# A change to a kernel

A Trainium2 kernel in Tile. Each change is traced through the code before it is run; then its result is given, and at the end why.

## The inputs

From the reference program:

~~~python
D_MODEL = 1024
BATCH = 1
SEQ = 256
DEPTH = 2
DEC_BATCH = 8
DEC_SEQ = 8
PAST_LEN = 1024
PAGE_SIZE = 128
MIX_W = D_MODEL
SSD_W = MIX_W // 2
SSD_HD = 64
SSD_H = SSD_W // SSD_HD
SSD_N = 128
SSD_G = 2
SSD_CONV = 4
SSD_CHUNK = 128
SSD_CONV_DIM = SSD_W + 2 * SSD_G * SSD_N
POOL_W = MIX_W // 4
POOL_WINDOWS = (2, 4, 8, 16)
POOL_GC = POOL_W // len(POOL_WINDOWS)
POOL_KEEP = max(POOL_WINDOWS) - 1
NSA_W = MIX_W // 4
NSA_HD = 64
NSA_H = NSA_W // NSA_HD
CMP_STRIDE = 16
CMP_LEN = 2 * CMP_STRIDE
CMP_HID = 2 * NSA_HD
SLC_BLOCK = 64
N_SELECT = 16
WINDOW = 512
Q_BLOCK = 128
ROPE_DIM = NSA_HD // 4
ROPE_THETA = 500000.0
D_FF = 4 * D_MODEL
FFN_CONV = 3
RMS_EPS = 1e-6
OFF_Z = SSD_W
OFF_XBC = OFF_Z + SSD_CONV_DIM
OFF_DT = OFF_XBC + SSD_H
OFF_POOL = OFF_DT + POOL_W
OFF_Q = OFF_POOL + NSA_W
OFF_KV = OFF_Q + 6 * NSA_HD
IN_W = OFF_KV + 3 * NSA_H
IN_SPLITS = (OFF_Z, OFF_XBC, OFF_DT, OFF_POOL, OFF_Q, OFF_KV)
kernel_name = 'hymba_ssd_pool_nsa_decode_step'
~~~

## The kernel

This version passes the check below. Parts that the changes do not touch are left out, as marked.

~~~python
import numpy as np
D, T, L = 1024, 320, 2
TOK = [(0, 128), (128, 128), (256, 64)]
NEG = -1.0e30
EPS = 1e-6
_o = 0
for _n, _w in (("ID", 128), ("ONE", 128), ("TRI", 128), ("TRIU", 128), ("TRIS", 64), ("TRIUS", 64), ("GM", 128), ("SEL", 256), ("REP", 192),
               ("CAU", 128), ("CMP", 32), ("HS", 12), ("NEW", 8), ("WOLD", 8), ("COS", 24), ("SIN", 24), ("RW", 2),
               ("IC", 32), ("J1", 14), ("BM", 4)):
    globals()["C_" + _n] = _o
    _o += _w
NCST = _o
# ... lines 13 to 29 left out
    same = q[:, None] // 8 == q[None] // 8
# ... lines 31 to 41 left out
    for qt in range(2):
# ... lines 43 to 61 left out
def prep(a):
    cc = np.ascontiguousarray
    A = {}
# ... lines 65 to 67 left out
    vec, wg, wd, wna, wnb, w1, w2, pw = [], [], [], [], [], [], [], []
    for l in range(L):
# ... lines 70 to 92 left out
        for q in range(8):
            for i in range(4):
                d = np.asarray(a['ffn_w_down'][l])[512 * q:512 * q + 512, 256 * i:256 * i + 256]
                dn.append(d.reshape(4, 128, 256).transpose(1, 0, 2).reshape(128, 1024))
        wg.append(np.stack(g))
        wd.append(np.stack(dn))
        n = lambda w: w.reshape(8, 128, -1).transpose(1, 0, 2)
        wna.append(n(np.concatenate([wi[:, 1800:2056], wi[:, 2440:2452], wi[:, 1536:1544]], 1)))
        wnb.append(n(wi[:, 2056:2440]))
        pk = lambda w, k: np.asarray(w).reshape(16, 2, 64, k).transpose(1, 2, 0, 3).reshape(128, 16 * k)
        w1.append(np.stack([pk(a['nsa_w1_k'][l], 128), pk(a['nsa_w1_v'][l], 128)]))
# ... lines 104 to 107 left out
        w2.append(np.concatenate([np.asarray(a['nsa_w2_k'][l]), np.asarray(a['nsa_w2_v'][l]),
                                  pk(a['nsa_pe_k'][l], 1), pk(a['nsa_pe_v'][l], 1), bd.reshape(128, 256)], 1))
    A["wd"] = cc(np.stack(wd))
    A["vec"], A["wg"], A["wna"], A["wnb"] = cc(np.stack(vec)), cc(np.stack(wg)), cc(np.stack(wna)), cc(np.stack(wnb))
    A["w1"], A["w2"] = cc(np.stack(w1)), cc(np.stack(w2))
    c = np.asarray(a['cache_nsa_kv'])
    A["ccmp"] = cc(c.reshape(L, 80, 64, 2, 4, 64)[:, :, :, :, :2].transpose(0, 1, 3, 5, 2, 4).reshape(L, 80, 128, 128))
    ks = c[:, :, :, 2].reshape(L, 80, 2, 64, 64).transpose(0, 1, 2, 4, 3).reshape(L, 80, 128, 64)
    A["cslc"] = cc(np.concatenate([ks, c[:, :, :, 3]], 3))
    A["pt"] = cc(np.asarray(a['page_table']).reshape(1, 64))
    w = np.asarray(a['state_nsa_win'])
# ... lines 119 to 125 stand in the diff
    A["s_ssm"] = cc(np.asarray(a['state_ssm']).transpose(0, 4, 1, 2, 3).reshape(L, 128, 8, 512))
    return A
def post(o):
    cc = np.ascontiguousarray
    y = o["o_y"].transpose(2, 1, 0).reshape(T, D)
    rows = o["o_rows"]
    rp = rows[:, :, :2].transpose(0, 2, 1, 3).reshape(L, 256, 6, 64)
# ... lines 133 to 137 left out
    return (cc(y[None, :256]), cc(y[256:].reshape(8, 8, D)), cc(rp[:, None, :, :4]), cc(rs[:, :, :, :4]),
            cc(rp[:, None, :, 4:]), cc(wins), cc(cv[:, None, :3]), cc(cv[:, 3:].reshape(L, 8, 3, 1024)),
            cc(o["o_ssp"].reshape(L, 128, 8, 64).transpose(0, 2, 3, 1)[:, None]),
            cc(o["o_sss"].reshape(L, 128, 8, 8, 64).transpose(0, 2, 3, 4, 1)),
            cc(po[:, None, :15]), cc(po[:, 15:].reshape(L, 8, 15, 256)),
            cc(ff[:, None, :2]), cc(ff[:, 2:].reshape(L, 8, 2, 4096)))
def build(ctx, tc, nc, A):
    from types import SimpleNamespace
    import concourse.bass as bass
    from concourse import mybir
    F32, F32R, I32 = mybir.dt.float32, mybir.dt.float32r, mybir.dt.int32
    AF, OP = mybir.ActivationFunctionType, mybir.AluOpType
    X, XY = mybir.AxisListType.X, mybir.AxisListType.XY
    PE, DVE, ACT, POOL, SP = nc.tensor, nc.vector, nc.scalar, nc.gpsimd, nc.sync
    def pool(n, b, **k):
# ... lines 153 to 170 stand in the diff
    sd = pool("sd", 3, space=bass.MemoryType.PSUM)
    def n2(shape, name):
        return n2_p.tile(shape, F32, name=name, tag="n2")
    def d2(name):
        return d2_p.tile([128, 512], F32, name=name, tag="d2")
    def tmp(name):
        return tmp_p.tile([128, 455], F32, name=name, tag="tmp")
    def pairs(name, n=2):
        ts = [A_p.tile([128, 2, T], F32, name=name, tag="A") for _ in range(n)]
        return ts, [ts[i // 2][:, i % 2] for i in range(2 * n)]
    def n1(name):
# ... lines 182 to 187 stand in the diff
        return sd.tile([128, 512], F32, name=name, tag="sd")
    xd = dram.tile([128, 8, T], F32, name="xd")
    def load_x(src):
        ts, x = pairs("x", 4)
        for i in range(4):
            SP.dma_start(ts[i], src[:, 2 * i:2 * i + 2])
        return x
    x = load_x(A["xT"])
    cst = one.tile([128, NCST], F32, name="cst")
    pt = one.tile([1, 64], I32, name="pt")
    ident = cst[:, C_ID:C_ID + 128]
    ones = cst[:, C_ONE:C_ONE + 128]
    def mm(out, l, r, start=True, stop=True):
        return PE.matmul(out, l, r, start=start, stop=stop, skip_group_check=True)
    def transpose(out, in_):
        k = in_.shape[0]
        return PE.transpose(out, in_, ident[:k, :k])
    def tt(eng, out, a, b, op):
        return eng.tensor_tensor(out, a, b, op)
    def samp(ap, w, o, n):
        return ap.rearrange("p (b w) -> p b w", w=w)[:, :, o:o + n]
    def b8(ap):
        return ap.rearrange("p (b q) -> p b q", q=8)
    def hp(a):
        return a.rearrange("p (h d) -> p h d", h=8)
    def rms(S, width):
        ps = sdt("ss")
        for j, (t0, n) in enumerate(TOK):
            mm(ps[:n, j:j + 1], S[:, t0:t0 + n], ones[:, 0:1])
        v = s2.tile([128, 3], F32, name="ms", tag="ms")
        POOL.memset(v, 1.0)
        DVE.tensor_scalar(v[:, 0:2], ps[:, 0:2], 1.0 / width, EPS, op0=OP.mult, op1=OP.add)
        DVE.tensor_scalar(v[:64, 2:3], ps[:64, 2:3], 1.0 / width, EPS, op0=OP.mult, op1=OP.add)
        y = s2.tile([128, 3], F32, name="rs", tag="rs")
        t = s2.tile([128, 3], F32, name="rt", tag="rt")
        DVE.tensor_scalar(y.bitcast(I32), v.bitcast(I32), -0.5, 1597463007.0, op0=OP.mult, op1=OP.add)
        for _ in range(3):
            tt(DVE, t, y, y, OP.mult)
            DVE.scalar_tensor_tensor(t, t, -0.5, v, op0=OP.mult, op1=OP.mult)
            DVE.scalar_tensor_tensor(y, t, 1.5, y, op0=OP.add, op1=OP.mult)
        pb = sdt("rb")
        for j, (t0, n) in enumerate(TOK):
            dg = tmp("dg")[:, :128]
            DVE.tensor_scalar(dg[:n, :n], ident[:n, :n], y[:n, j:j + 1], None, op0=OP.mult)
            mm(pb[:, t0:t0 + n], ones[:n, :], dg[:n, :n])
        rb = s2.tile([128, T], F32, name="rb", tag="rb")
        ACT.activation(rb, pb[:, :T], AF.Copy)
        return y, rb
    def split_into(h, lo, src):
        ACT.activation(h, src, AF.Copy)
        tt(DVE, lo, src, h.bitcast(F32), OP.subtract)
# ... lines 239 to 246 stand in the diff
        ps = (big, sd, ns)[slot].tile([128, 512], F32, name="mt", tag=("big", "sd", "ns")[slot])
        h, lo = hl
        n = len(xh)
        for k in range(n):
            s = slice(step * k + off, step * k + off + 128)
            mm(ps[:, :T], h[:, s], xh[k], start=k == 0, stop=False)
            mm(ps[:, :T], h[:, s], xl[k], start=False, stop=False)
            mm(ps[:, :T], lo[:, s], xh[k], start=False, stop=k == n - 1)
        return ps
    def sq_acc(S, src, first, eng):
        if first:
            ACT.activation(S, src, AF.Square)
        else:
            q = tmp("sq")[:, :T]
            ACT.activation(q, src, AF.Square)
            tt(eng, S, S, q, OP.add)
    def prenorm(x, wcol, vec, upd):
        xh = xn_p.tile([128, 8, T], F32R, name="xh", tag="xh")
        xl = xn_p.tile([128, 8, T], F32R, name="xl", tag="xl")
        S = s2.tile([128, T], F32, name="S", tag="S")
        for k in range(8):
# ... lines 268 to 270 left out
            ACT.activation(xh[:, k], x[k], AF.Identity, scale=w)
# ... lines 272 to 274 left out
    def updater(mixo, w, rb):
        def f(x, k):
            t = tmp("xt")[:, :T]
            DVE.scalar_tensor_tensor(t, mixo[k], w(k), rb, op0=OP.mult, op1=OP.mult)
# ... lines 279 to 285 stand in the diff
                SP.dma_start(t[:, i], A[src][l, bass.ds(r, 1)].rearrange("o p c -> (o p) c"))
        return t
    def params(l):
        c = SimpleNamespace(l=l)
        c.vec = s2.tile([128, NV], F32, name="vec", tag="vec")
        SP.dma_start(c.vec, A["vec"][l])
        c.V = lambda i: c.vec[:, i:i + 1]
# ... lines 293 to 303 stand in the diff
            pss = [nst("nat") for _ in TOK]
            for k in range(8):
                if k % 2 == 0:
                    hh, ll = wsplit(A[src][l][:, k:k + 2].rearrange("p k c -> p (k c)"), 2 * width)
                s = slice((k % 2) * width, (k % 2) * width + width)
                for (t0, n), ps in zip(TOK, pss):
                    mm(ps[:n, :width], c.xh[k][:, t0:t0 + n], hh[:, s], start=k == 0, stop=False)
                    mm(ps[:n, :width], c.xl[k][:, t0:t0 + n], hh[:, s], start=False, stop=False)
# ... lines 312 to 329 stand in the diff
        tt(DVE, x1, t3, t2, OP.subtract)
        tt(DVE, t3, x2, cb, OP.mult)
        tt(DVE, x2, t3, t1, OP.add)
    def gates_dt(c):
        c.gt = gt = s1.tile([128, 3, 12], F32, name="gt", tag="gt")
        ACT.activation(gt, c.gd[:, :, 0:12], AF.Exp, scale=-1.0)
        DVE.tensor_scalar(gt, gt, 1.0, None, op0=OP.add)
        DVE.reciprocal(gt, gt)
        sh = [128, 3, 8]
        xd, e_, dn, s_, q_, dt, an = [s1.tile(sh, F32, name=n, tag=n) for n in ("xd", "e_", "dn", "s_", "q_", "dt", "an")]
        tt(DVE, xd, c.gd[:, :, 12:20], c.vec[:, None, V_DTB:V_DTB + 8].to_broadcast(sh), OP.add)
        DVE.tensor_scalar(e_, xd, -1.0, None, op0=OP.mult)
        tt(DVE, e_, xd, e_, OP.min)
        ACT.activation(e_, e_, AF.Exp)
        DVE.tensor_scalar(dn, e_, 2.0, None, op0=OP.add)
# ... lines 345 to 348 left out
        for i in (15, 13, 11, 9, 7, 5, 3):
            DVE.scalar_tensor_tensor(dn, dn, 1.0 / i, q_, op0=OP.add, op1=OP.mult)
        DVE.scalar_tensor_tensor(dn, dn, 1.0, s_, op0=OP.add, op1=OP.mult)
        DVE.tensor_scalar(xd, xd, 0.0, None, op0=OP.max)
        DVE.scalar_tensor_tensor(dt, dn, 2.0, xd, op0=OP.mult, op1=OP.add)
        ea = s1.tile([128, 8], F32, name="ea", tag="ea")
        ACT.activation(ea, c.vec[:, V_AL:V_AL + 8], AF.Exp)
        DVE.scalar_tensor_tensor(an, dt, -1.0, ea[:, None, :].to_broadcast(sh), op0=OP.mult, op1=OP.mult)
        c.dt, c.an = dt, an
    def xbc(c):
# ... lines 359 to 367 stand in the diff
            es = ext[:, 259:347]
            POOL.memset(ext[:, 0:3], 0.0)
            POOL.tensor_copy(samp(es, 11, 0, 3), scv[:, m])
            tt(DVE, ext[:, 3:259], ps[:, 0:256], c.rb[:, 0:256], OP.mult)
            tt(DVE, samp(es, 11, 3, 8), b8(ps[:, 256:T]), b8(c.rb[:, 256:T]), OP.mult)
            POOL.tensor_copy(ocv[:, m, 0:3], ext[:, 256:259])
            POOL.tensor_copy(ocv[:, m, 3:27].rearrange("p (b k) -> p b k", k=3), samp(es, 11, 8, 3))
            cv = tmp("cv")
            DVE.tensor_scalar(cv[:, 0:344], ext[:, 0:344], V(V_CW + 4 * m), None, op0=OP.mult)
            for k in range(1, 4):
                DVE.scalar_tensor_tensor(cv[:, 0:344], ext[:, k:k + 344], V(V_CW + 4 * m + k), cv[:, 0:344],
                                         op0=OP.mult, op1=OP.add)
            dst = c.xsT[m] if m < 4 else c.BC[m - 4]
            ACT.activation(dst[:, 0:256], cv[:, 0:256], AF.Silu, bias=V(V_CB + m))
            ACT.activation(b8(dst[:, 256:T]), samp(cv[:, 259:347], 11, 0, 8), AF.Silu, bias=V(V_CB + m))
        SP.dma_start(A["o_conv"][l], ocv)
    def zgate(c):
        _, c.sz = pairs("sz")
        for m in range(4):
            ps = mtile(wsplit(A["wg"][c.l, 4 + m // 2, m % 2]), c.xh, c.xl)
            tt(DVE, c.sz[m], ps[:, :T], c.rb, OP.mult)
# ... lines 389 to 397 stand in the diff
        for m in range(2):
            ps = mtile(wsplit(A["wg"][l, 6, m]), c.xh, c.xl)
            pex, ua, ub, pld = tmp("pex"), tmp("ua"), tmp("ub"), tmp("pld")
            es = pex[:, 271:455]
            POOL.memset(pex[:, 0:15], 0.0)
            POOL.tensor_copy(samp(es, 23, 0, 15), spl[:, m])
            tt(DVE, pex[:, 15:271], ps[:, 0:256], c.rb[:, 0:256], OP.mult)
            tt(DVE, samp(es, 23, 15, 8), b8(ps[:, 256:T]), b8(c.rb[:, 256:T]), OP.mult)
            POOL.tensor_copy(opl[:, m, 0:15], pex[:, 256:271])
            POOL.tensor_copy(opl[:, m, 15:135].rearrange("p (b k) -> p b k", k=15), samp(es, 23, 8, 15))
            tt(POOL, ua[:, 1:455], pex[:, 1:455], pex[:, 0:454], OP.add)
            if m == 0:
                tt(POOL, ub[hi_, 3:455], ua[hi_, 3:455], ua[hi_, 1:453], OP.add)
            else:
                tt(POOL, ub[:, 3:455], ua[:, 3:455], ua[:, 1:453], OP.add)
                tt(POOL, ua[:, 7:455], ub[:, 7:455], ub[:, 3:451], OP.add)
                tt(POOL, ub[hi_, 15:455], ua[hi_, 15:455], ua[hi_, 7:447], OP.add)
            tt(POOL, ua[lo_, 15:31], ua[lo_, 15:31], ic[lo_, m], OP.mult)
            tt(POOL, ub[hi_, 15:31], ub[hi_, 15:31], ic[hi_, m], OP.mult)
            for r, s in ((lo_, ua), (hi_, ub)):
                rw = cst[r, C_RW + m:C_RW + m + 1]
                DVE.scalar_tensor_tensor(pld[r, 0:256], s[r, 15:271], rw, pex[r, 15:271], op0=OP.mult, op1=OP.subtract)
                DVE.scalar_tensor_tensor(b8(pld[r, 256:T]), samp(s[r, 271:455], 23, 15, 8), rw,
                                         samp(pex[r, 271:455], 23, 15, 8), op0=OP.mult, op1=OP.subtract)
            c.pld.append(pld)
        SP.dma_start(A["o_pool"][l], opl)
# ... lines 424 to 432 left out
    def ssd(c):
        l, V, an, dt, xsT, BC = c.l, c.V, c.an, c.dt, c.xsT, c.BC
        ps = sdt("ac")
# ... lines 436 to 445 left out
        for i, (t0, n, tri, triu) in enumerate(CH):
# ... lines 447 to 450 left out
            for hh in range(2):
                pa = sdt("abc")
# ... lines 453 to 511 left out
            else:
# ... lines 513 to 516 left out
                for q in range(2):
# ... lines 518 to 530 left out
                    for j in range(4):
# ... lines 532 to 543 left out
                        tt(POOL, hp(hn), hp(h), El[:, :, 4 * q + j:4 * q + j + 1].to_broadcast([128, 8, 64]), OP.mult)
                        tt(DVE, hn, hn, pn, OP.add)
                        SP.dma_start(A["o_sss"][l][:, 4 * q + j], hn)
                    yo = d2("yo")
                    ACT.activation(yo, ph, AF.Copy)
# ... lines 549 to 552 left out
                    sl = slice(256 + 32 * q, 288 + 32 * q)
                    for hf in range(2):
                        r = slice(64 * hf, 64 * hf + 64)
                        for k in range(2):
                            pv = py[r, 256 * k:256 * k + 256].rearrange("p (m j i) -> p m j i", m=2, j=4)[:, :, :, 0:8]
                            ev = Et[k][r, hf::2, 32 * q:32 * q + 32]
                            tt(DVE, yof[r, 2 * k:2 * k + 2].rearrange("p m (j i) -> p m j i", i=8), pv,
                               ev.rearrange("p m (j i) -> p m j i", i=8), OP.mult)
                    for m in range(4):
                        tt(POOL, xsT[m][:, sl], xsT[m][:, sl], yof[:, m], OP.add)
    def ssd_norm(c):
        ys = c.xsT
        S = s2.tile([128, T], F32, name="S", tag="S")
# ... lines 566 to 568 left out
        _, rs = rms(S, 512)
        for m in range(4):
            DVE.scalar_tensor_tensor(ys[m], ys[m], c.V(V_SN + m), rs, op0=OP.mult, op1=OP.mult)
            split_into(c.mh[:, m], c.ml[:, m], ys[m])
# ... lines 573 to 605 stand in the diff
            for kv in range(2):
                ps = nst("cs")
                pv = ps[:, 0:126].rearrange("p (b c) -> p b c", b=2)
                for kk in range(16):
                    hi, k8 = kk // 8, kk % 8
# ... lines 611 to 618 stand in the diff
            ACT.activation(c.cvb[g][:, b0:b0 + 2].rearrange("p b c -> p (b c)"), ps[:80, 0:128], AF.Copy)
    def nsa_prep(c):
        l, kvn, qn = c.l, c.kvn, c.qn
        pcl = n2([128, 2, 8, 16], "pcl")
        c.KT = KT = s1.tile([64, 528], F32, name="KT", tag="KT")
        c.qT = [n2([64, 4, 128], "qT") for _ in range(2)]
        kvd = n2([128, 2, 2, 2, 64], "kvd")
# ... lines 626 to 632 stand in the diff
                transpose(ps[:, 128 * i:128 * i + 128], kvd[:, j, i].rearrange("p u d -> p (u d)"))
            transpose(ps[:64, 256:384], kvn[:, j, 128:192])
            transpose(ps[:64, 384:512], kvn[:, j, 256:320])
            for i in range(2):
                for par in range(2):
                    r = slice(64 * par, 64 * par + 64)
                    v = ps[r, 128 * i:128 * i + 128].rearrange("p (c k u) -> p k c u", k=8, u=2)[:, :, :, par]
                    if par:
                        ACT.activation(pcl[r, i, :, 8 * j:8 * j + 8], v, AF.Copy)
                    else:
                        DVE.tensor_copy(pcl[r, i, :, 8 * j:8 * j + 8], v)
# ... lines 644 to 650 stand in the diff
        for kv in range(2):
            ps = nst("pc")
            for kk in range(16):
                hi, k8 = kk // 8, kk % 8
                mm(ps[:, 0:15], c.w1[kv][:, kk], pcl[:, kv, k8, hi:hi + 15], start=kk == 0, stop=kk == 15)
            ACT.activation(hc[:, kv, 0:15], ps[:, 0:15], AF.Gelu_apprx_tanh, bias=c.hb[:, kv:kv + 1])
        ps = nst("ckp")
        mm(ps[:64, 0:16], c.w2[:, 0:64], hc[:, 0, 0:16])
        DVE.tensor_copy(KT[:, 256:272], ps[:64, 0:16])
        ps = nst("cvp")
        hpd = n1("hpd").rearrange("p (h k) -> p h k", h=4)
        POOL.tensor_copy(hpd, hc[:, 1:2, :].to_broadcast([128, 4, 32]))
        mm(ps[:, 0:64], hpd.rearrange("p h k -> p (h k)"), c.w2[:, 64:128])
        c.cvd = s1.tile([128, 4, 64], F32, name="cvd", tag="cvd")
        POOL.memset(c.cvd, 0.0)
        for h in range(4):
            r = slice(32 * h, 32 * h + 32)
            DVE.tensor_copy(c.cvd[r, h], ps[r, 0:64])
        c.qsT = s1.tile([128, 8, 4, 8], F32, name="qsT", tag="qsT")
        ps = nst("qsT")
        for h in range(4):
# ... lines 672 to 719 stand in the diff
        DVE.tensor_scalar(sx, sx, 1e-30, None, op0=OP.max)
        DVE.reciprocal(sx, sx)
# ... lines 722 to 730 stand in the diff
        DVE.tensor_copy(pct, ps[:, 0:128])
        with tc.manual_schedule(engines={PE.engine}):
            pO = nst("O")
            for m in range(2):
                mm(pO[:, 128 * m:128 * m + 128], c.cvd[:, 2 * m:2 * m + 2].rearrange("p h d -> p (h d)"), pct,
                   start=m == 0, stop=False)
# ... lines 737 to 743 stand in the diff
                    ACT.activation(PT[:, :256 * nb], ps[:, :256 * nb], AF.Copy)
                else:
                    DVE.tensor_copy(PT[:, :256 * nb], ps[:, :256 * nb])
                r = 64 * (h % 2)
                for i in range(2 * nb):
                    o = 192 if i % 2 == 0 else 320
# ... lines 750 to 772 stand in the diff
        POOL.memset(Ps[:, 1095:1096], 0.0)
        ACT.activation(Ps[:, 1032:1095], pC[:, 264:327], AF.Exp, bias=nm[:, 0:1], accum_out=sx[:, 0:1])
        DVE.reciprocal(sx[:, 0:1], sx[:, 0:1])
        imp = s2.tile([128, 14], F32, name="imp", tag="imp")
        DVE.tensor_reduce(imp, Ps[:, 1036:1092].rearrange("p (j k) -> p j k", k=4), X, OP.add)
        tt(DVE, imp, imp, Ps[:, 1035:1088:4], OP.add)
        DVE.tensor_scalar(imp, imp, sx[:, 0:1], None, op0=OP.mult)
        pi = nst("imp")
        mm(pi[:, 0:14], cst[:, C_GM:C_GM + 128], imp)
        mn = s2.tile([128, 2], F32, name="mn", tag="mn")
        sj = s2.tile([128, 16], F32, name="sj", tag="sj")
        POOL.memset(sj, 0.0)
        DVE.tensor_reduce(mn[:, 0:1], pi[:, 0:14], X, OP.min)
        DVE.scalar_tensor_tensor(imp, pi[:, 0:14], mn[:, 0:1], cst[:, C_J1:C_J1 + 14], op0=OP.is_le, op1=OP.mult)
        DVE.tensor_reduce(mn[:, 1:2], imp, X, OP.max)
        DVE.tensor_scalar(sj[:, 1:15], imp, mn[:, 1:2], NEG, op0=OP.is_equal, op1=OP.mult)
        tt(DVE, Ps[:, 1096:1104], pC[:, 328:336], cst[:, C_NEW:C_NEW + 8], OP.add)
        tt(DVE, Ps[:, 1104:1112], pC[:, 0:8], cst[:, C_WOLD:C_WOLD + 8], OP.add)
        DVE.tensor_copy(Ps[:, 1112:1360], pC[:, 8:256])
        DVE.tensor_copy(Ps[:, 1360:1616], pD[:, 0:256])
        pA, pB = nst("sA"), nst("sB")
        for b in B:
            mm(pA[o[b]].rearrange("p (a t) -> p a t", a=8), qsT[0:64, 4 * g + b], sl[b][0:64, :, 0:64])
        for b in B:
            mm(pB[o[b]].rearrange("p (a t) -> p a t", a=8), qsT[64:128, 4 * g + b], sl[b][64:128, :, 0:64])
        tt(DVE, Ps[:, 1024:1032], pC[:, 256:264], cst[:, C_NEW:C_NEW + 8], OP.add)
        for hf, p_ in ((0, pA), (1, pB)):
            tt(DVE, Ps[:, 0:1024].rearrange("p (a h t) -> p a h t", a=8, h=2)[:, :, hf],
               p_.rearrange("p (a t) -> p a t", a=8), sj[:, hf:16:2, None].to_broadcast([128, 8, 64]), OP.add)
        pg = nst("gs")
        mm(pg[:, 0:12], cst[:64, C_SEL + 128 * g:C_SEL + 128 * g + 128], c.gt[:64, 2])
        gs = s1.tile([128, 12], F32, name="gs", tag="gs")
        gr = s1.tile([128, 3], F32, name="gr", tag="gr")
        tt(DVE, gs, pg[:, 0:12], cst[:, C_HS:C_HS + 12], OP.mult)
        DVE.tensor_reduce(gr, gs.rearrange("p (h c) -> p c h", c=3), X, OP.add)
        parts = ((0, 1032, 1096), (2, 1096, 1616), (1, 0, 1032))
        for i, a, b in parts:
            if i:
                DVE.tensor_reduce(nm[:, i:i + 1], Ps[:, a:b], X, OP.max, negate=True)
                ACT.activation(Ps[:, a:b], Ps[:, a:b], AF.Exp, bias=nm[:, i:i + 1], accum_out=sx[:, i:i + 1])
# ... lines 813 to 819 stand in the diff
            ps = nst("pTs")
            PT = n2([128, 4, 128], "PT")
            cnt = min(4, 13 - i0)
            rows = 128 if i0 < 12 else 80
            for i in range(cnt):
                transpose(ps[:rows, 128 * i:128 * i + 128], srcs[i0 + i])
            v = ps[:rows, 0:128 * cnt].rearrange("p (i r) -> p i r", r=128)
            if i0 % 8:
                ACT.activation(PT[:rows, 0:cnt], v, AF.Copy)
            else:
# ... lines 830 to 843 stand in the diff
        t0 = 256 + 32 * g
        for hf in range(2):
            r = slice(64 * hf, 64 * hf + 64)
            DVE.tensor_copy(c.nT[r, :, t0:t0 + 32].rearrange("p m (b q) -> p m b q", q=8),
                            ps[r, 0:128].rearrange("p (b h q) -> p h b q", b=4, h=4)[:, hf::2])
    def out_proj(c):
        mhk, mlk = [c.mh[:, k] for k in KO], [c.ml[:, k] for k in KO]
        _, mixo = pairs("mixo", 4)
        S = s2.tile([128, T], F32, name="S", tag="S")
        for m in range(8):
            ps = mtile(wsplit(A["wg"][c.l, 7 + m // 2, m % 2]), mhk, mlk)
            ACT.activation(mixo[m], ps[:, :T], AF.Copy)
            sq_acc(S, ps[:, :T], m == 0, DVE)
        _, rb = rms(S, D)
        return updater(mixo, lambda k: c.V(V_MPOST + k), rb)
    def ffn(c, x, upd):
        l, V = c.l, c.V
        xh, xl, S = prenorm(x, V_FPRE, c.vec, upd)
        _, rb = rms(S, D)
        _, fo = pairs("fo", 4)
        acts = []
        def gate_val(m, sff, off):
            pg = mtile(wsplit(A["wg"][l, 11 + m, 0]), xh, xl, slot=ROT[2 * m % 8])
            ext = tmp("fext")
            es = ext[:, 258:338]
            POOL.memset(ext[:, 0:2], 0.0)
            POOL.tensor_copy(samp(es, 10, 0, 2), sff[:, m % 8])
# ... lines 871 to 873 left out
            POOL.tensor_copy(off[:, m % 8, 2:18].rearrange("p (b k) -> p b k", k=2), samp(es, 10, 8, 2))
            cv = tmp("fc")
            ACT.activation(cv[:, 0:336], ext[:, 0:336], AF.Identity, scale=V(V_FW + 3 * m), bias=V(V_FB + m))
            for k in (1, 2):
                DVE.scalar_tensor_tensor(cv[:, 0:336], ext[:, k:k + 336], V(V_FW + 3 * m + k), cv[:, 0:336],
                                         op0=OP.mult, op1=OP.add)
            ACT.activation(cv[:, 0:336], cv[:, 0:336], AF.Gelu_apprx_tanh)
            pv = mtile(wsplit(A["wg"][l, 11 + m, 1]), xh, xl, slot=ROT[(2 * m + 1) % 8])
            a = tmp("fa")[:, :T]
            tt(DVE, a, pv[:, :T], rb, OP.mult)
            tt(POOL, a[:, 0:256], a[:, 0:256], cv[:, 0:256], OP.mult)
            tt(POOL, b8(a[:, 256:T]), b8(a[:, 256:T]), samp(cv[:, 258:338], 10, 0, 8), OP.mult)
            hl = A_p.tile([128, 2, T], F32R, name="act", tag="A")
            split_into(hl[:, 0], hl[:, 1], a)
            acts.append((hl[:, 0], hl[:, 1]))
        S2 = s2.tile([128, T], F32, name="S", tag="S")
        def down(q):
            ks = acts[4 * q:4 * q + 4]
            for mg in range(4):
                hl = wsplit(A["wd"][l, 4 * q + mg])
                for m in (2 * mg, 2 * mg + 1):
                    ps = mtile(hl, [a[0] for a in ks], [a[1] for a in ks], 256, 128 * (m % 2), ROT[m])
                    if q == 0:
                        ACT.activation(fo[m], ps[:, :T], AF.Copy)
                    else:
                        tt(DVE, fo[m], fo[m], ps[:, :T], OP.add)
                    if q == 7:
                        sq_acc(S2, fo[m], m == 0, DVE)
# ... lines 902 to 910 stand in the diff
                    SP.dma_start(A["o_ffn"][l][:, 4 * q - 4:4 * q + 4], off)
            if q:
                down(q - 1)
        _, rb = rms(S2, D)
# ... lines 915 to 919 left out
    for l in range(L):
        c.xh, c.xl, S = prenorm(x, V_MPRE, c.vec, upd)
        if l == 0:
            SP.dma_start(cst, A["cst"])
        else:
# ... lines 925 to 946 stand in the diff
        c.mh = xn_p.tile([128, 8, T], F32R, name="mh", tag="xh")
        c.ml = xn_p.tile([128, 8, T], F32R, name="ml", tag="xl")
        pool_out(c)
        for m in range(2):
            split_into(c.mh[:, 6 + m], c.ml[:, 6 + m], c.nT[:, m])
        ssd_norm(c)
        SP.dma_start(A["o_winold"][l], A["wnat"][l][:, 8:512])
        upd = out_proj(c)
        x = load_x(xd if l else A["xT"])
# ... lines 956 to 961 stand in the diff
            compress(n, (2, 3))
            c = n
    for k in range(8):
        upd(x, k)
        SP.dma_start(A["o_y"][:, k], x[k])
# ... lines 967 to 974 left out
    A = {n: nc.dram_tensor(n, v.shape, mybir.dt.from_np(v.dtype), kind="ExternalInput").ap() for n, v in arrays.items()}
# ... lines 976 to 981 left out
~~~

## The check

Each version is built for the chip and then run in the instruction-level simulator with its race detector on. The run must end, and the outputs must be finite and agree with the reference within bounds. A version can fail by a data race, a semaphore race, a deadlock, NaN or inf, wrong values, a read of memory that it has not written, or a refusal by the build. The simulator fills memory that was never written with NaN and refuses most reads of bytes that still belong to an earlier tile. Tile gives a tile its slot at its first write; tiles of one tag take their slots in the order in which the code first writes them, while other ready work may be reordered; a deadlock over slots is found when the kernel is built.

## Change 1, to the kernel above

~~~diff
--- before.py
+++ after.py
@@ -119,7 +119,7 @@
     A["wnat"] = cc(w.reshape(L, 8, 512, 128))
     wk = w[:, :, :, 0].reshape(L, 8, 2, 256, 64).transpose(0, 2, 4, 1, 3).reshape(L, 128, 8, 256)
     wv = w[:, :, :, 1].reshape(L, 8, 4, 128, 64).transpose(0, 3, 1, 2, 4).reshape(L, 128, 8, 256)
-    A["wst"] = cc(np.stack([wk, wv], 3))
+    A["wst"] = cc(np.stack([wk, wv], 1))
     A["s_conv"] = cc(np.asarray(a['state_ssd_conv']).reshape(L, 8, 3, 8, 128).transpose(0, 4, 3, 1, 2))
     A["s_pool"] = cc(np.asarray(a['state_pool']).reshape(L, 8, 15, 2, 128).transpose(0, 4, 3, 1, 2))
     A["s_ffn"] = cc(np.asarray(a['state_ffn_conv']).reshape(L, 8, 2, 32, 128).transpose(0, 4, 3, 1, 2))
@@ -153,18 +153,20 @@
         return ctx.enter_context(tc.tile_pool(name=n, bufs=b, **k))
     one = pool("one", 1)
     raw_p = pool("raw", 3)
-    whl = pool("whl", 3)
+    wh_p = pool("wh", 3)
+    wl_p = pool("wl", 2)
     xn_p = pool("xn", 1)
-    c8_p = pool("c8", 3)
-    w8_p = pool("w8", 2)
+    w8_p = pool("w8", 6)
     A_p = pool("A", 14)
-    n2_p = pool("n2", 7)
+    n2_p = pool("n2", 4)
+    wv_p = pool("wv", 1)
     n1_p = pool("n1", 3)
     d2_p = pool("d2", 4)
     d1_p = pool("d1", 4)
     tmp_p = pool("tmp", 6)
     s1 = pool("s1", 1)
     s2 = pool("s2", 2)
+    io_p = pool("io", 3)
     dram = pool("dram", 1, space=bass.MemoryType.DRAM)
     big = pool("big", 2, space=bass.MemoryType.PSUM)
     ns = pool("ns", 3, space=bass.MemoryType.PSUM)
@@ -182,6 +184,8 @@
         return n1_p.tile([128, 128], F32, name=name, tag="n1")
     def d1(name, dt=F32):
         return d1_p.tile([128, 256], dt, name=name, tag="d1")
+    def io(name, n):
+        return io_p.tile([128, 270], F32, name=name, tag="io")[:, :n]
     def nst(name):
         return ns.tile([128, 512], F32, name=name, tag="ns")
     def sdt(name):
@@ -239,8 +243,8 @@
     def wsplit(src, width=1024):
         w = raw_p.tile([128, 1024], F32, name="raw", tag="raw")
         SP.dma_start(w[:, :width], src)
-        h = whl.tile([128, 1024], F32R, name="wh", tag="wh")
-        lo = whl.tile([128, 1024], F32R, name="wl", tag="wl", bufs=2)
+        h = wh_p.tile([128, 1024], F32R, name="wh", tag="wh")
+        lo = wl_p.tile([128, 1024], F32R, name="wl", tag="wl")
         split_into(h[:, :width], lo[:, :width], w[:, :width])
         return h, lo
     def mtile(hl, xh, xl, step=128, off=0, slot=0):
@@ -279,7 +283,7 @@
             tt(POOL if k % 2 else DVE, x[k], x[k], t, OP.add)
         return f
     def gather(l, src, g):
-        t = c8_p.tile([128, 16, 128], F32, name="cache", tag="c8")
+        t = w8_p.tile([128, 16, 128], F32, name="cache", tag="w8")
         with tc.manual_schedule(engines={SP.engine}):
             for i in range(16):
                 r = SP.value_load(pt[0:1, 16 * g + i:16 * g + i + 1], min_val=0, max_val=79)
@@ -293,11 +297,12 @@
         return c
     def natural(c):
         l = c.l
-        c.qn = s1.tile([128, 3, 256], F32, name="qn", tag="qn")
+        c.q2 = [A_p.tile([128, j, 256], F32, name="qn", tag="A") for j in (2, 1)]
+        c.qn = [c.q2[0][:, 0], c.q2[0][:, 1], c.q2[1][:, 0]]
         c.gd = s1.tile([128, 3, 20], F32, name="gd", tag="gd")
         c.kvn = s1.tile([128, 3, 384], F32, name="kvn", tag="kvn")
-        for t_ in (c.qn, c.gd, c.kvn):
-            POOL.memset(t_[64:128, 2], 0.0)
+        for t_ in (c.qn[2], c.gd[:, 2], c.kvn[:, 2]):
+            POOL.memset(t_[64:128], 0.0)
         rn8 = s1.tile([128, 3], F32, name="rn8", tag="rn8")
         DVE.tensor_scalar(rn8, c.rn, 0.125, None, op0=OP.mult)
         for src, width in (("wna", 276), ("wnb", 384)):
@@ -312,18 +317,18 @@
                     mm(ps[:n, :width], c.xh[k][:, t0:t0 + n], ll[:, s], start=False, stop=k == 7)
             for j, ((t0, n), ps) in enumerate(zip(TOK, pss)):
                 if src == "wna":
-                    ACT.activation(c.qn[:n, j], ps[:n, :256], AF.Copy, scale=rn8[:n, j:j + 1])
+                    ACT.activation(c.qn[j][:n], ps[:n, :256], AF.Copy, scale=rn8[:n, j:j + 1])
                     DVE.tensor_scalar(c.gd[:n, j], ps[:n, 256:276], c.rn[:n, j:j + 1], None, op0=OP.mult)
                 else:
                     ACT.activation(c.kvn[:n, j], ps[:n, :384], AF.Copy, scale=c.rn[:n, j:j + 1])
-    def rope(t, heads, stride, tag):
-        co = cst[:, C_COS:C_COS + 24].rearrange("p (j d) -> p j d", j=3)
-        si = cst[:, C_SIN:C_SIN + 24].rearrange("p (j d) -> p j d", j=3)
+    def rope(t, j0, nj, heads, stride):
+        co = cst[:, C_COS + 8 * j0:C_COS + 8 * (j0 + nj)].rearrange("p (j d) -> p j d", j=nj)
+        si = cst[:, C_SIN + 8 * j0:C_SIN + 8 * (j0 + nj)].rearrange("p (j d) -> p j d", j=nj)
         v = t.rearrange("p j (h s) -> p j h s", s=stride)
         x1, x2 = v[:, :, :, 0:8], v[:, :, :, 8:16]
-        sh = [128, 3, heads, 8]
+        sh = [128, nj, heads, 8]
         cb, sb = co[:, :, None, :].to_broadcast(sh), si[:, :, None, :].to_broadcast(sh)
-        t1, t2, t3 = [s1.tile(sh, F32, name="rp", tag=f"rp{i}{tag}") for i in range(3)]
+        t1, t2, t3 = [tmp("rp")[:, :8 * nj * heads].rearrange("p (j h s) -> p j h s", j=nj, h=heads) for i in range(3)]
         tt(DVE, t1, x1, sb, OP.mult)
         tt(DVE, t2, x2, sb, OP.mult)
         tt(DVE, t3, x1, cb, OP.mult)
@@ -359,9 +364,9 @@
         l, V = c.l, c.V
         _, c.xsT = pairs("xsT")
         _, c.BC = pairs("BC")
-        scv = s1.tile([128, 8, 8, 3], F32, name="scv", tag="scv")
+        scv = io("scv", 192).rearrange("p (m b k) -> p m b k", m=8, b=8)
         SP.dma_start(scv, A["s_conv"][l])
-        ocv = s1.tile([128, 8, 27], F32, name="ocv", tag="ocv")
+        ocv = io("ocv", 216).rearrange("p (m k) -> p m k", m=8)
         for m in range(8):
             ps = mtile(wsplit(A["wg"][l, m // 2, m % 2]), c.xh, c.xl)
             ext = tmp("ext")
@@ -389,9 +394,9 @@
             ACT.activation(c.sz[m], c.sz[m], AF.Silu)
     def pooling(c):
         l = c.l
-        spl = s1.tile([128, 2, 8, 15], F32, name="spl", tag="spl")
+        spl = io("spl", 240).rearrange("p (m b k) -> p m b k", m=2, b=8)
         SP.dma_start(spl, A["s_pool"][l])
-        opl = s1.tile([128, 2, 135], F32, name="opl", tag="opl")
+        opl = io("opl", 270).rearrange("p (m k) -> p m k", m=2)
         ic = cst[:, C_IC:C_IC + 32].rearrange("p (m t) -> p m t", m=2)
         lo_, hi_ = slice(0, 64), slice(64, 128)
         c.pld = []
@@ -573,33 +578,27 @@
     def load_w1(c):
         c.w2 = s1.tile([128, 416], F32, name="w2", tag="w2")
         SP.dma_start(c.w2, A["w2"][c.l])
+        ck = s1.tile([128, 4, 80], F32, name="ckT", tag="ckT")
+        c.ckT = [ck[0:64], ck[64:128]]
+        c.cvb = [s1.tile([80, 4, 64], F32, name="cvb", tag=f"cvb{g}") for g in range(2)]
         c.w1 = []
         for kv in range(2):
             w = w8_p.tile([128, 16, 128], F32, name="w1", tag="w8")
             SP.dma_start(w, A["w1"][c.l, kv].rearrange("p (k c) -> p k c", k=16))
             c.w1.append(w)
+    def enc_bias(c):
         c.hb = s1.tile([128, 2], F32, name="hb", tag="hb")
+        ps = nst("hb")
         for kv in range(2):
-            acc = n1("pa")
             for kk in range(16):
-                s = c.w2[:, 128 + 16 * kv + kk:129 + 16 * kv + kk]
-                if kk == 0:
-                    POOL.tensor_scalar(acc, c.w1[kv][:, kk], s, None, op0=OP.mult)
-                else:
-                    t = n1("pat")
-                    POOL.tensor_scalar(t, c.w1[kv][:, kk], s, None, op0=OP.mult)
-                    tt(POOL, acc, acc, t, OP.add)
-            ps = nst("hb")
-            mm(ps[:, 0:1], acc, ones[:, 0:1])
-            DVE.tensor_copy(c.hb[:, kv:kv + 1], ps[:, 0:1])
-    def compress(c, units):
+                o = 128 + 16 * kv + kk
+                mm(ps[:, kv:kv + 1], c.w1[kv][:, kk], c.w2[:, o:o + 1], start=kk == 0, stop=kk == 15)
+        DVE.tensor_copy(c.hb, ps[:, 0:2])
+    def compress(c, units, chs=None):
         l = c.l
-        if not hasattr(c, "ckT"):
-            c.ckT = [s1.tile([64, 4, 80], F32, name="ckT", tag=f"ckT{g}") for g in range(2)]
-            c.cvb = [s1.tile([80, 4, 64], F32, name="cvb", tag=f"cvb{g}") for g in range(2)]
         for gg in units:
             g, b0 = gg // 2, 2 * (gg % 2)
-            ch = gather(l, "ccmp", gg)
+            ch = chs.pop(0) if chs else gather(l, "ccmp", gg)
             chv = ch.rearrange("p a c -> p (a c)").rearrange("p (b c s) -> p b c s", b=2, s=16)
             hT = n2([128, 512], "hT")[:, :320].rearrange("p (v b c) -> p v b c", v=2, b=2)
             POOL.memset(hT, 0.0)
@@ -611,8 +610,9 @@
                     mm(pv, c.w1[kv][:, kk], chv[:, :, hi:hi + 63, 2 * k8 + kv], start=kk == 0, stop=kk == 15)
                 ACT.activation(hT[:, kv, :, 8:71], pv, AF.Gelu_apprx_tanh, bias=c.hb[:, kv:kv + 1])
             ps = nst("cks")
-            mm(ps[:64, 0:160], c.w2[:, 0:64], hT[:, 0].rearrange("p b c -> p (b c)"))
-            ACT.activation(c.ckT[g][:, b0:b0 + 2].rearrange("p b c -> p (b c)"), ps[:64, 0:160], AF.Copy)
+            r = slice(64 * g, 64 * g + 64)
+            mm(ps[r, 0:160], c.w2[:, 0:64], hT[:, 0].rearrange("p b c -> p (b c)"))
+            ACT.activation(c.ckT[g][:, b0:b0 + 2].rearrange("p b c -> p (b c)"), ps[r, 0:160], AF.Copy)
             ps = nst("cvs")
             for b in range(2):
                 mm(ps[:80, 64 * b:64 * b + 64], hT[:, 1, b], c.w2[:, 64:128])
@@ -626,7 +626,7 @@
         qd = n2([64, 4, 2, 64], "qd")
         for u in range(2):
             POOL.tensor_copy(kvd[:, :, :, u], kvn[:, 0:2, 0:128].rearrange("p j (i d) -> p j i d", i=2))
-            POOL.tensor_copy(qd[:, :, u], qn[:64, 2].rearrange("p (h d) -> p h d", h=4))
+            POOL.tensor_copy(qd[:, :, u], qn[2][:64].rearrange("p (h d) -> p h d", h=4))
         for j in range(2):
             ps = nst("kT")
             for i in range(2):
@@ -644,7 +644,7 @@
             ACT.activation(KT[:, 272 * j:272 * j + 256], ps[:64, 256:512], AF.Copy)
             ps = nst("qT")
             for h in range(4):
-                transpose(ps[:64, 128 * h:128 * h + 128], qn[:, j, 64 * h:64 * h + 64])
+                transpose(ps[:64, 128 * h:128 * h + 128], qn[j][:, 64 * h:64 * h + 64])
             ACT.activation(c.qT[j], ps[:64].rearrange("p (h t) -> p h t", h=4), AF.Copy)
         hc = n1("hc")[:, :64].rearrange("p (v k) -> p v k", v=2)
         POOL.memset(hc, 0.0)
@@ -672,48 +672,53 @@
             transpose(ps[:, 64 * h:64 * h + 64], qd[:, h].rearrange("p u d -> p (u d)"))
         ACT.activation(c.qsT.rearrange("p b h q -> p h b q"),
                        ps[:, 0:256].rearrange("p (h b q) -> p h b q", h=4, b=8), AF.Copy)
+        c.nT = A_p.tile([128, 2, T], F32, name="nT", tag="A")
+    def new_rows(c):
+        kvn = c.kvn
         pk = nst("kn")
-        transpose(pk[:64, 0:64], kvn[:64, 2, 128:192])
-        transpose(pk[:64, 64:128], kvn[:64, 2, 256:320])
         for g in range(2):
             for i, o in ((0, 0), (1, 72)):
-                DVE.tensor_copy(c.ckT[g][:, :, o:o + 8], b8(pk[:64, 64 * i + 32 * g:64 * i + 32 * g + 32]))
+                k0 = 128 + 128 * i - 64 * g
+                transpose(pk[:, 128 * g + 64 * i:128 * g + 64 * i + 64], kvn[:64, 2, k0:k0 + 128])
+                DVE.tensor_copy(c.ckT[g][:, :, o:o + 8],
+                                b8(pk[64 * g:64 * g + 64, 128 * g + 64 * i + 32 * g:128 * g + 64 * i + 32 * g + 32]))
             for b in range(4):
                 r0 = 32 * g + 8 * b
                 for o, k in ((0, 192), (72, 320)):
                     SP.dma_start(c.cvb[g][o:o + 8, b], kvn[r0:r0 + 8, 2, k:k + 64])
-        c.nT = A_p.tile([128, 2, T], F32, name="nT", tag="A")
-    def nsa_prompt(c, qt):
-        kvn = c.kvn
+    def prompt_scores(c, qt):
         nb = qt + 1
-        Sx = w8_p.tile([128, 4, 528], F32, name="Sx", tag="w8")
+        Sx = w8_p.tile([128, 4, 512], F32, name="Sx", tag="w8")
+        Cx = n1("Cx")[:, :64].rearrange("p (h k) -> p h k", h=4)
+        c.Sx.append(Sx)
         for h in range(4):
             lq = c.qT[qt][:, h]
             for c0, cn in ((0, 272), (272, 256))[:nb]:
                 ps = nst("sc")
+                s0 = 256 if c0 else 0
                 mm(ps[:, :cn], lq, c.KT[:, c0:c0 + cn])
                 if nb == 1 or c0:
-                    tt(DVE, Sx[:, h, c0:c0 + 256].rearrange("p (s k) -> p s k", s=2),
+                    tt(DVE, Sx[:, h, s0:s0 + 256].rearrange("p (s k) -> p s k", s=2),
                        ps[:, :256].rearrange("p (s k) -> p s k", s=2),
                        cst[:, None, C_CAU:C_CAU + 128].to_broadcast([128, 2, 128]), OP.add)
                 else:
                     ACT.activation(Sx[:, h, 0:256], ps[:, :256], AF.Copy)
                 if c0 == 0:
-                    tt(DVE, Sx[:, h, 256:272], ps[:, 256:272], cst[:, C_CMP + 16 * qt:C_CMP + 16 * qt + 16], OP.add)
-        nm = s1.tile([128, 3, 4], F32, name="nm", tag="nm")
-        sx = s1.tile([128, 3, 4], F32, name="sx", tag="sx")
-        DVE.tensor_reduce(nm[:, 0], Sx[:, :, 256:272], X, OP.max)
+                    tt(DVE, Cx[:, h], ps[:, 256:272], cst[:, C_CMP + 16 * qt:C_CMP + 16 * qt + 16], OP.add)
+        nm = s2.tile([128, 3, 4], F32, name="nm", tag="nm")
+        sx = s2.tile([128, 3, 4], F32, name="sx", tag="sx")
+        DVE.tensor_reduce(nm[:, 0], Cx, X, OP.max)
         blk = []
         for h in range(4):
             for s in range(2):
                 v = Sx[:, h, 128 * s:128 * s + 128]
                 if qt:
-                    v = bass.AP(tensor=Sx.tensor, offset=v.offset, ap=[list(v.ap[0]), [272, 2], [1, 128]])
+                    v = bass.AP(tensor=Sx.tensor, offset=v.offset, ap=[list(v.ap[0]), [256, 2], [1, 128]])
                 blk.append((h, s, v))
                 DVE.tensor_reduce(nm[:, 1 + s, h:h + 1], v, XY if qt else X, OP.max)
         DVE.tensor_scalar(nm, nm, -1e29, -1.0, op0=OP.max, op1=OP.mult)
         for h in range(4):
-            ACT.activation(Sx[:, h, 256:272], Sx[:, h, 256:272], AF.Exp, bias=nm[:, 0, h:h + 1],
+            ACT.activation(Cx[:, h], Cx[:, h], AF.Exp, bias=nm[:, 0, h:h + 1],
                            accum_out=sx[:, 0, h:h + 1])
         for h, s, v in blk:
             ACT.activation(v, v, AF.Exp, bias=nm[:, 1 + s, h:h + 1], accum_out=sx[:, 1 + s, h:h + 1])
@@ -722,9 +727,12 @@
         tt(DVE, sx, sx, c.gt[:, qt].rearrange("p (h c) -> p c h", c=3), OP.mult)
         Pc = n1("Pc").rearrange("p (h k) -> p h k", h=4)
         POOL.memset(Pc, 0.0)
-        tt(POOL, Pc[:, :, 0:16], Sx[:, :, 256:272], sx[:, 0, :, None].to_broadcast([128, 4, 16]), OP.mult)
+        tt(POOL, Pc[:, :, 0:16], Cx, sx[:, 0, :, None].to_broadcast([128, 4, 16]), OP.mult)
         for h, s, v in blk:
             DVE.tensor_scalar(v, v, sx[:, 1 + s, h:h + 1], None, op0=OP.mult)
+        c.Pc.append(Pc)
+    def prompt_out(c, qt):
+        kvn, nb, Sx, Pc = c.kvn, qt + 1, c.Sx[qt], c.Pc[qt]
         ps = nst("pct")
         transpose(ps[:, 0:128], Pc.rearrange("p h k -> p (h k)"))
         pct = n1("pct")
@@ -737,7 +745,7 @@
             for h in range(4):
                 ps = nst("pT")
                 for i in range(2 * nb):
-                    c0 = 128 * (i % 2) + 272 * (i // 2)
+                    c0 = 128 * i
                     transpose(ps[:, 128 * i:128 * i + 128], Sx[:, h, c0:c0 + 128])
                 PT = n2([128, 512], "PT")
                 if h % 2:
@@ -750,23 +758,25 @@
                     mm(pO[r:r + 64, 128 * (h // 2):128 * (h // 2) + 128], kvn[:, i // 2, o:o + 64],
                        PT[:, 128 * i:128 * i + 128], start=False, stop=i == 2 * nb - 1)
         ACT.activation(c.nT[:, :, 128 * qt:128 * qt + 128], pO[:, 0:256].rearrange("p (m t) -> p m t", m=2), AF.Copy)
-    def nsa_sample(c, g):
-        l, qsT = c.l, c.qsT
-        sls = [gather(l, "cslc", 2 * g + i) for i in range(2)]
-        sl = [sls[b // 2][:, 8 * (b % 2):8 * (b % 2) + 8] for b in range(4)]
-        ws = [n2([128, 2, 256], "ws") for _ in range(4)]
-        for b in range(4):
-            SP.dma_start(ws[b], A["wst"][l][:, 4 * g + b])
+    def sample_load(c, g):
+        c.ws[g] = [wv_p.tile([128, 4, 256], F32, name=n, tag=n) for n in ("wk", "wv")]
+        for kv in range(2):
+            SP.dma_start(c.ws[g][kv], A["wst"][c.l, kv][:, 4 * g:4 * g + 4])
+        c.sl[g] = []
+        for t in [gather(c.l, "cslc", 2 * g + i) for i in range(2)]:
+            c.sl[g] += [t[:, 0:8], t[:, 8:16]]
+    def sample_scores(c, g):
+        l, qsT, ws, sl = c.l, c.qsT, c.ws[g], c.sl[g]
+        Ps = c.Ps[g] = w8_p.tile([128, 1616], F32, name="Ps", tag="w8")
         pC, pD = nst("sC"), nst("sD")
         o = [slice(32 * b, 32 * b + 32) for b in range(4)]
         B = range(4)
         for b in B:
-            mm(pC[o[b], 256:336], qsT[0:64, 4 * g + b], c.ckT[g][:, b])
+            mm(pC[o[b], 256:336], qsT[64 * g:64 * g + 64, 4 * g + b], c.ckT[g][:, b])
         for b in B:
-            mm(pC[o[b], 0:256], qsT[0:64, 4 * g + b], ws[b][0:64, 0])
+            mm(pC[o[b], 0:256], qsT[0:64, 4 * g + b], ws[0][0:64, b])
         for b in B:
-            mm(pD[o[b], 0:256], qsT[64:128, 4 * g + b], ws[b][64:128, 0])
-        Ps = w8_p.tile([128, 1616], F32, name="Ps", tag="w8")
+            mm(pD[o[b], 0:256], qsT[64:128, 4 * g + b], ws[0][64:128, b])
         nm = s2.tile([128, 3], F32, name="nms", tag="nms")
         sx = s2.tile([128, 3], F32, name="sxs", tag="sxs")
         DVE.tensor_reduce(nm[:, 0:1], pC[:, 264:327], X, OP.max, negate=True)
@@ -813,7 +823,11 @@
                 DVE.reciprocal(sx[:, i:i + 1], sx[:, i:i + 1])
             tt(DVE, sx[:, i:i + 1], sx[:, i:i + 1], gr[:, i:i + 1], OP.mult)
             DVE.tensor_scalar(Ps[:, a:b], Ps[:, a:b], sx[:, i:i + 1], None, op0=OP.mult)
-        srcs = [Ps[:, 1104 + 128 * k:1232 + 128 * k] for k in range(4)] + [Ps[:, 128 * a:128 * a + 128] for a in range(8)]
+    def sample_out(c, g):
+        Ps, ws, sl = c.Ps[g], c.ws[g], c.sl[g]
+        o = [slice(32 * b, 32 * b + 32) for b in range(4)]
+        B = range(4)
+        srcs = [Ps[:, 128 * a:128 * a + 128] for a in range(8)] + [Ps[:, 1104 + 128 * k:1232 + 128 * k] for k in range(4)]
         srcs += [Ps[:, 1024:1104]]
         pO = nst("Os")
         for i0 in range(0, 13, 4):
@@ -830,14 +844,14 @@
                 DVE.tensor_copy(PT[:rows, 0:cnt], v)
             for i in range(i0, i0 + cnt):
                 for b in B:
-                    if i < 4:
-                        v, r = ws[b][:, 1, 64 * i:64 * i + 64], 128
-                    elif i < 12:
-                        v, r = sl[b][:, i - 4, 64:128], 128
+                    if 8 <= i < 12:
+                        v, r = ws[1][:, b, 64 * (i - 8):64 * (i - 8) + 64], 128
+                    elif i < 8:
+                        v, r = sl[b][:, i, 64:128], 128
                     else:
                         v, r = c.cvb[g][:, b], 80
                     mm(pO[o[b], 0:64], PT[:r, i - i0, o[b]], v, start=i == 0, stop=i == 12)
-        os_ = s2.tile([128, 2, 64], F32, name="os_", tag="os_")
+        os_ = n1("os_").rearrange("p (a d) -> p a d", a=2)
         ACT.activation(os_, pO[:, None, 0:64].to_broadcast([128, 2, 64]), AF.Copy)
         ps = nst("oT")
         transpose(ps[:, 0:128], os_.rearrange("p a d -> p (a d)"))
@@ -902,9 +916,9 @@
         for q in range(9):
             if q < 8:
                 if q % 2 == 0:
-                    sff = s2.tile([128, 8, 8, 2], F32, name="sff", tag="sff")
+                    sff = io("sff", 128).rearrange("p (m b k) -> p m b k", m=8, b=8)
                     SP.dma_start(sff, A["s_ffn"][l][:, 4 * q:4 * q + 8])
-                    off = s2.tile([128, 8, 18], F32, name="off", tag="off")
+                    off = io("off", 144).rearrange("p (m k) -> p m k", m=8)
                 for i in range(4):
                     gate_val(4 * q + i, sff, off)
                 if q % 2:
@@ -925,22 +939,47 @@
             for k in range(8):
                 SP.dma_start(xd[:, k], x[k])
         c.rn, c.rb = rms(S, D)
+        c.Sx, c.Pc, c.Ps, c.ws, c.sl = [], [], {}, {}, {}
         natural(c)
-        rope(c.qn, 4, 64, "q")
-        rope(c.kvn, 3, 128, "k")
+        rope(c.q2[0], 0, 2, 4, 64)
+        rope(c.q2[1], 2, 1, 4, 64)
+        rope(c.kvn, 0, 3, 3, 128)
         SP.dma_start(A["o_rows"][l], c.kvn)
         gates_dt(c)
         if l == 0:
             SP.dma_start(pt, A["pt"])
             load_w1(c)
-            compress(c, range(4))
-        nsa_prep(c)
-        p0 = tc.cur_priority
-        nsa_prompt(c, 0)
-        nsa_prompt(c, 1)
-        nsa_sample(c, 0)
-        nsa_sample(c, 1)
-        xbc(c)
+            enc_bias(c)
+            chs = [gather(l, "ccmp", i) for i in range(2)]
+            nsa_prep(c)
+            prompt_scores(c, 0)
+            compress(c, (0, 1), chs)
+            xbc(c)
+            prompt_out(c, 0)
+            compress(c, (2, 3))
+            new_rows(c)
+            prompt_scores(c, 1)
+            sample_load(c, 0)
+            prompt_out(c, 1)
+            sample_scores(c, 0)
+            sample_load(c, 1)
+            sample_scores(c, 1)
+            sample_out(c, 0)
+            sample_out(c, 1)
+        else:
+            nsa_prep(c)
+            new_rows(c)
+            sample_load(c, 0)
+            prompt_scores(c, 0)
+            prompt_scores(c, 1)
+            prompt_out(c, 0)
+            sample_scores(c, 0)
+            prompt_out(c, 1)
+            sample_load(c, 1)
+            sample_scores(c, 1)
+            sample_out(c, 0)
+            sample_out(c, 1)
+            xbc(c)
         ssd(c)
         zgate(c)
         pooling(c)
@@ -956,6 +995,7 @@
         if l + 1 < L:
             n = params(l + 1)
             load_w1(n)
+            enc_bias(n)
             compress(n, (0, 1))
         upd = ffn(c, x, upd)
         if l + 1 < L:
~~~

### Trace

1. Hunks in order, facts only.
- `wst`: axis order becomes [L, 2, 128, 8, 256].
- Pools: `whl` becomes `wh` 3 / `wl` 2; `c8` goes; `w8` 2→6; `n2` 7→4; new `wv` (1) and `io` (3).
- `gather` uses tag `w8`; `qn` becomes two `A` tiles; rope takes three `tmp` tiles.
- `scv`, `ocv`, `spl`, `opl`, `sff`, `off` move to `io`.
- `ckT` becomes one [128,4,80] tile, half g on partitions 64g. Encoder bias moves to PE. `compress` writes `ps[r]`.
- New rows: 128-wide transposes. `Sx` loses its 16 compressed columns to `Cx` in `n1`.
- Sample code splits into load, scores and out; `ckT[g]` is multiplied with `qsT[64 * g:64 * g + 64, ...]`.
- The main loop is reordered per layer.

2. Space, changed tags only, bytes per partition. `c8`+`w8` was 3·8192+2·8448=41472, now 49152: +7680. `n2` −6144, `wv` +8192, `qn` −3072, `rp` −2016, `scv/ocv/spl/opl` −3672, `sff/off` −2176, `io` +3240, `ckT` −1280, `os_` −1024, `nm/sx` +96. The sum is −176 before slots are rounded up to 32 bytes and −128 after, so space does not grow.

3. Does `w8` run out in layer 0? Order: w1k, w1v, ch0, ch1, Sx0, ch2 (six), then ch3. ch0 is last read in `compress(c, (0, 1), chs)`, earlier in code, so ch3 gets its slot. Then Sx1, sl0a, sl0b, Ps0 take slots freed by ch1, Sx0, w1 and ch2/ch3. Next come sl1a, sl1b, Ps1. Live at the peak: sl0 two, Ps0, sl1 two, Ps1 = 6. Sx1 ended in `prompt_out(c, 1)`. In layer 1: sl0 two, Sx0, Sx1, Ps0, then sl1 two and Ps1, with Sx0 and Sx1 ended by both `prompt_out` calls. Six suffices.

4. `n2` with four: first writes are kvd, qd, pcl, qT0, then qT1. kvd's last read is `transpose(..., kvd[:, j, i]...)` at j=1, ahead of qT1's copy, so qT1 can take kvd's slot. At the end qd, pcl, qT0, qT1 are four. Later only the qT tiles plus hT or PT are live. It closes.

5. `n1` with three: in layer 1 Cx0, Pc0, Cx1, then Pc1 after Cx0's last read (`tt(POOL, Pc[:, :, 0:16], Cx, ...)`). `pct` follows Cx1's last read. `io`: sff and off of one pair hold two; the next sff takes the third, and the next off follows the previous pair's release. Both close.

6. `wv` has one slot per name. `sample_load(c, 1)` writes `wv` while `ws[0][1]` is still needed by `sample_out(c, 0)`, later in code. Would the gather behind it on SP starve `sample_scores(c, 1)`, whose `pA`/`pB` must be first written before `sample_out(c, 0)`'s PSUM tiles? That is a cycle only if the wv load must precede the gather. The gather has another tag, `w8`, and no data from wv; the wv load stands outside `manual_schedule`, so ready gather work may be placed ahead of it. `sample_scores(c, 1)` reads only `ws[0]`, the `wk` tile, already free. The cycle is not forced, though some risk stays.

7. `Sx` indices. For qt=1 the blocks are `[[256, 2], [1, 128]]` at 128s, and the transposes use c0=128i: i=0,1 are keys 0–255, i=2,3 are 256–511, matching `s0 = 256 if c0 else 0`. For qt=0 only 0–255 is written and read. `Cx[:, h]` is written for each h at c0==0. Values hold.

8. New rows. g=0,i=0: k0=128, source 128–191 lands on partitions 0–63. g=1,i=0: k0=64, source 128–191 lands on 64–127. g=1,i=1: k0=192, source 256–319 lands on 64–127. The reads take `pk[64 * g:64 * g + 64, 128 * g + 64 * i + 32 * g...]`, the right 32 tokens. In layer 0 both `compress` calls precede `new_rows`; in layer 1 compression ended in the previous layer. `cvb` is likewise fully written first.

9. `enc_bias`: two accumulation groups in one bank, columns 0 and 1. The second's start clears the bits, but the first has run all 16 steps; `kv` is the outer loop. Result equals the old sum.

10. `sample_out` order: i 0–7 use `sl[b][:, i, 64:128]`, 8–11 `ws[1][:, b, 64 * (i - 8)...]`, 12 `cvb`. `srcs` is permuted identically; start at 0, stop at 12. `wst[l, kv][:, 4g:4g+4]` gives [128,4,256], matching the tile. Correct.

11. `qn`: rows 64–127 of `c.qn[2]` are zeroed, the rest written by ACT; rope covers j 0–1 on `q2[0]` and 2 on `q2[1]` with matching `C_COS + 8 * j0`. `p0` has no printed reader.

12. Row tiles in `sample_scores`. The old code used `qsT[0:64, ...]` for every write into `pC`, and `qsT[64:128, ...]` only into `pD` and `pB`. New g=0: `mm(pC[o[b], 256:336], qsT[0:64...])`, then `mm(pC[o[b], 0:256], qsT[0:64...])`: one row tile. New g=1: the first four have K on partitions 64–127, tiles (64, 32b), columns 256–335 of `pC`. The next four have K on 0–63, tiles (0, 32b), columns 0–255 of the same `pC`. Is anything between them? Both are PE writes to disjoint columns, with no reader between.

13. The Trainium skill's PSUM page says different row tiles may not access one PSUM bank at the same time, that software must synchronise them, and that two such writes of one tiling mode into one bank × quadrant raise `PSUM_COLLISION` at 4 or more fp32 columns per matmul. Its TensorE page says matmuls in different row groups run concurrently, starting about 4 ns apart. Starts and ends in program order therefore do not separate them. Tile gives two TensorE instructions queue order only. Distance does not close it: b=0 at (64,0) and b=0 at (0,0) are four matmuls apart in quadrant 0, with nothing but queue order between the two.

14. Could other new code do the same? `compress` into `ps[r]` uses K=128. `new_rows` uses K=64 from partition 0 only. `enc_bias` uses K=128. `pA`/`pB` stay separate. Only g=1 of `sample_scores` mixes row starts, in both layers.

15. Weighing. Slots, space, indices and values close, with a small residual on the SP order of step 6. The strongest finding is the unordered pair in `pC` for g=1, first met in layer 0: row tile 64 and row tile 0 write one bank with nothing between. It counts as a PSUM bank conflict if the detector models row tiles; if it treats PE writes as ordered, the numbers are right and the version passes. The forecast is a PSUM bank conflict at that pair, with real doubt.

Verdict before the run: it fails with a data race (chance of passing: 46 in 100).

### Result

The version failed with a data race.

~~~text
PsumBankConflict: PSUM bank conflict (core 0): PE WRITE(sC_10254) and the earlier PE WRITE(sC_10254) both use PSUM bank 3, partitions 0-31, and nothing orders them: the earlier instruction is PE instruction #4261 and engine PE is only synchronized with PE instructions through #4252. PSUM collision: two Tensor Engine matmuls from different row tiles (stationary operands at SBUF partitions 64 and 0, tiling mode 64x32) write the same PSUM bank quadrant (partitions 0-31 and 0-31) without ordering. The PE array runs different row tiles of one tiling mode concurrently; on trn2 this is NRT error 1004 (PSUM_COLLISION) at 4 or more fp32 columns per matmul and silently wrong sums at 1-2 columns.
Prior Instruction I-10256 :  PE Matmult out=[dt.float32@sC_10254_set+256:[[512, 32], [1, 80]]] in=[dt.float32@ckT_4064_set+20480:[[320, 64], [1, 80]], dt.float32@qsT_9269_set+16512:[[256, 64], [1, 32]]] start_tensor_calc=True stop_tensor_calc=True tile_size=(64, 32) tile_position=(64, 0) 
Current Instruction I-10260 :  PE Matmult wait:S[DMAHW4_49]>=976 out=[dt.float32@sC_10254_set:[[512, 32], [1, 256]]] in=[dt.float32@wk_9921_set:[[1024, 64], [1, 256]], dt.float32@qsT_9269_set+128:[[256, 64], [1, 32]]] start_tensor_calc=True stop_tensor_calc=True tile_size=(64, 32) tile_position=(0, 0) 
~~~

## Trying a fix

Steps 12 and 13 found this. `ckT_4064_set+20480` is 64 rows of 320 and `qsT_9269_set+16512` is 64·256+128, so I-10256 is the g=1, b=0 product at tile (64, 0); I-10260 writes the same `sC_10254` bank from (0, 0). The repair gives each row tile its own bank.

~~~diff
--- before.py
+++ after.py
@@ -770,8 +770,9 @@
         Ps = c.Ps[g] = w8_p.tile([128, 1616], F32, name="Ps", tag="w8")
         pC, pD = nst("sC"), nst("sD")
+        pK = pD if g else pC
         o = [slice(32 * b, 32 * b + 32) for b in range(4)]
         B = range(4)
         for b in B:
-            mm(pC[o[b], 256:336], qsT[64 * g:64 * g + 64, 4 * g + b], c.ckT[g][:, b])
+            mm(pK[o[b], 256:336], qsT[64 * g:64 * g + 64, 4 * g + b], c.ckT[g][:, b])
         for b in B:
             mm(pC[o[b], 0:256], qsT[0:64, 4 * g + b], ws[0][0:64, b])
@@ -780,7 +781,7 @@
         nm = s2.tile([128, 3], F32, name="nms", tag="nms")
         sx = s2.tile([128, 3], F32, name="sxs", tag="sxs")
-        DVE.tensor_reduce(nm[:, 0:1], pC[:, 264:327], X, OP.max, negate=True)
+        DVE.tensor_reduce(nm[:, 0:1], pK[:, 264:327], X, OP.max, negate=True)
         POOL.memset(Ps[:, 1095:1096], 0.0)
-        ACT.activation(Ps[:, 1032:1095], pC[:, 264:327], AF.Exp, bias=nm[:, 0:1], accum_out=sx[:, 0:1])
+        ACT.activation(Ps[:, 1032:1095], pK[:, 264:327], AF.Exp, bias=nm[:, 0:1], accum_out=sx[:, 0:1])
         DVE.reciprocal(sx[:, 0:1], sx[:, 0:1])
         imp = s2.tile([128, 14], F32, name="imp", tag="imp")
@@ -797,5 +798,5 @@
         DVE.tensor_reduce(mn[:, 1:2], imp, X, OP.max)
         DVE.tensor_scalar(sj[:, 1:15], imp, mn[:, 1:2], NEG, op0=OP.is_equal, op1=OP.mult)
-        tt(DVE, Ps[:, 1096:1104], pC[:, 328:336], cst[:, C_NEW:C_NEW + 8], OP.add)
+        tt(DVE, Ps[:, 1096:1104], pK[:, 328:336], cst[:, C_NEW:C_NEW + 8], OP.add)
         tt(DVE, Ps[:, 1104:1112], pC[:, 0:8], cst[:, C_WOLD:C_WOLD + 8], OP.add)
         DVE.tensor_copy(Ps[:, 1112:1360], pC[:, 8:256])
@@ -806,5 +807,5 @@
         for b in B:
             mm(pB[o[b]].rearrange("p (a t) -> p a t", a=8), qsT[64:128, 4 * g + b], sl[b][64:128, :, 0:64])
-        tt(DVE, Ps[:, 1024:1032], pC[:, 256:264], cst[:, C_NEW:C_NEW + 8], OP.add)
+        tt(DVE, Ps[:, 1024:1032], pK[:, 256:264], cst[:, C_NEW:C_NEW + 8], OP.add)
         for hf, p_ in ((0, pA), (1, pB)):
             tt(DVE, Ps[:, 0:1024].rearrange("p (a h t) -> p a h t", a=8, h=2)[:, :, hf],
~~~

For g=1 the compressed scores go to free columns 256–335 of `pD`, whose other writes also use row tile 64; `pC` keeps row tile 0 only. All four readers follow `pK`. Space is unchanged. For g=1 `sD` is first written before `sC` and held until `Ps[:, 1024:1032]`, while `pC` is released earlier, so three `ns` slots still suffice. The remaining risk is a later fault that the early stop hid. Chance of passing: 82 in 100.

The patched version passed the check.

The run confirms that with the compressed scores of g=1 in `pD` the version builds and agrees with the reference; no further fault appeared. The patched version was not run on a chip. It cures the fault: for both g, `sC` is now written only from row tile 0 and `sD` only from row tile 64, and no wait was added between the matmuls. No part of the change is given up; `sD` is only held longer for g=1. The printed code shows no second place to mend.

## Why change 1 failed

The deciding rule is the one of step 13, from the Trainium skill's PSUM page: different row tiles may not write one bank at once, and software must keep them apart. The message reports it for one bank quadrant. Between two TensorE instructions Tile gives queue order only, which does not keep them apart. Before the change `ckT` lay on partitions 0 to 63 for both g, so every write into `pC` used row tile 0. By the message it is a fault on trn2 too: both writes are wider than the 4 columns from which error 1004 is raised.

The trace in hindsight. Steps 12 and 13 decided it, and both hold. The claim in step 13 that b=0 at (64,0) and b=0 at (0,0) lie four matmuls apart agrees with ids I-10256 and I-10260. The message settles the doubt in step 15: the detector does model row tiles. Step 6, on SP order and a slot cycle, left a risk open; the failing version was built and reached the simulator, so no slot deadlock was found there. The patched version leaves those loads as they are and passed. Step 2's sum of −176 bytes recounts, the rounding of slots to 32 bytes left aside.

To carry over. When a change moves a matmul operand to another start partition, list every matmul that writes the same PSUM bank. Where two of them in one tiling mode use different row tiles, write the same bank quadrant and have nothing but queue order between them, give each row tile its own bank or order the two writes, for example with a wait or an explicit drain.
